# A change to a kernel

A Trainium2 kernel in Tile for eight cores. Each change is traced through the code before it is run; then its result is given, and at the end why.

## The inputs

From the reference program:

~~~python
D_MODEL = 2048
BATCH = 1
SEQ = 128
DEPTH = 2
DEC_BATCH = 1
DEC_SEQ = 512
PAST_LEN = 128
GRID_W = 64
N_DIR = 2
EPS = 1e-6
ROPE_BASE = 10000.0
GLA_HEADS = 6
GLA_DK = 64
GLA_DV = 128
GLA_WIDTH = GLA_HEADS * GLA_DV
GLA_QK_WIDTH = GLA_HEADS * GLA_DK
GLA_LORA = 16
GLA_CHUNK = 64
GLA_GATE_NORM = 16.0
GLA_LOG_DECAY_MIN = -1.0
CM_GROUPS = 4
CM_GROUP_DIM = 128
CM_WIDTH = CM_GROUPS * CM_GROUP_DIM
CM_CHUNK = 128
RW_HEADS = 12
RW_HEAD_DIM = 64
RW_WIDTH = RW_HEADS * RW_HEAD_DIM
RW_DECAY_LORA = 64
RW_ICLR_LORA = 64
RW_GN_EPS = 64e-5
MIX_WIDTH = GLA_WIDTH + CM_WIDTH + RW_WIDTH
SPLIT_SIZES = (GLA_QK_WIDTH, GLA_QK_WIDTH, GLA_WIDTH, GLA_WIDTH, GLA_LORA,
               CM_WIDTH, CM_WIDTH, CM_WIDTH,
               RW_WIDTH, RW_WIDTH, RW_WIDTH, RW_WIDTH, RW_DECAY_LORA, RW_ICLR_LORA)
IN_WIDTH = 7056
kernel_name = 'hybrid_gla_chunkmlp_rwkv7_dit_step'
_first_inputs = setup_float32
_narrow_inputs = setup_float32
~~~

The reference program's inputs, by name, type and shape, before any split over the cores:

~~~text
x_prompt: bfloat16 [1, 128, 2048]
x_sample: bfloat16 [1, 512, 2048]
state_gla: bfloat16 [1, 2, 2, 6, 64, 128]
state_rwkv: bfloat16 [1, 2, 2, 12, 64, 64]
c: bfloat16 [1, 2048]
c_ctx: bfloat16 [2048]
w_mod: bfloat16 [2, 2048, 6144]
b_mod: bfloat16 [2, 6144]
norm_w: bfloat16 [2, 2048]
w_in: bfloat16 [2, 2048, 7056]
w_out: bfloat16 [2, 2048, 2048]
gla_a2: bfloat16 [2, 2, 16, 384]
gla_a_bias: bfloat16 [2, 2, 384]
gla_norm_w: bfloat16 [2, 768]
cm_norm_w: bfloat16 [2, 512]
cm_ws: bfloat16 [2, 4, 128, 128]
cm_bs: bfloat16 [2, 4, 128]
rw_w0: bfloat16 [2, 2, 768]
rw_w2: bfloat16 [2, 2, 64, 768]
rw_a0: bfloat16 [2, 2, 768]
rw_a2: bfloat16 [2, 2, 64, 768]
rw_kk: bfloat16 [2, 768]
rw_ka: bfloat16 [2, 768]
rw_rk: bfloat16 [2, 12, 64]
rw_gn_w: bfloat16 [2, 768]
final_norm_w: bfloat16 [2048]
~~~

## The kernel

This version passes the check below. Parts that the changes do not touch are left out, as marked.

~~~python
import numpy as np
import ml_dtypes
from contextlib import ExitStack
from concourse import mybir
import concourse.bass as bass
ACT = mybir.ActivationFunctionType
ALU = mybir.AluOpType
BF = mybir.dt.bfloat16
F32 = mybir.dt.float32
I32 = mybir.dt.int32
NCORE = 8
T = 640
NT = 5
NCH = 10
C0 = float(np.exp(-0.5))
SEGS = ((0, 0, 128), (1, 128, 640))
def input_shard_spec():
    return {}
def _consts():
    p = np.arange(128)
    q = p % 64
    b = p // 64
# ... lines 23 to 46 left out
    mm = m % 64
# ... lines 48 to 72 left out
    return arr.astype(ml_dtypes.bfloat16), off
def kernel(tc, ins, outs):
    with ExitStack() as es:
        _build(es, tc, ins, outs)
def _build(es, tc, ins, outs):
    nc = tc.nc
    es.enter_context(nc.allow_low_precision(reason="bf16 data"))
    GR = [list(range(NCORE))]
# ... lines 81 to 94 left out
    def tab(vals):
        e = vals[0]
        slope = vals[1] - vals[0]
        if slope:
            e = e + slope * pid
        for j in range(1, 8):
            d = vals[j] - vals[j - 1] - slope
            if d:
                e = e + d * ((pid + (8 - j)) >> 3)
        return nc.s_assert_within(e, min(vals), max(vals), skip_runtime_bounds_check_because="a table over the 8 core indices") if not isinstance(e, int) else e
    def PB(w="R"):
        return pb.tile([128, 1024], F32, name="pb" + w)
    def PS(dt=F32):
        return psm.tile([128, 512 if dt == F32 else 1024], dt, name="pst")
    def V(t, lo, n):
        return t[:, lo:lo + n]
    mm = nc.tensor.matmul
    arr, off = _consts()
    cdram = nc.inline_tensor(arr)
    CW = arr.shape[1]
    C = cst.tile([128, CW], BF, name="C")
    CE = off["tri"][0]
    nc.sync.dma_start(out=C[:, 0:CE], in_=cdram[:, 0:CE])
    def cc_(k, lo=0, n=None):
        o, w = off[k]
        return C[:, o + lo:o + (w if n is None else lo + n)]
# ... lines 121 to 129 left out
    MK = cst.tile([128, 4], F32, name="MK")
    nc.sync.dma_start(out=MK[:], in_=mkd[bass.ds(pid, 1), :, :].rearrange("a p c -> (a p) c"))
    R = list(range(8))
# ... lines 133 to 137 left out
    prm = cst.tile([128, 128], BF, name="prm")
    nc.vector.memset(prm[:], 0.0)
    ROW = {}
    rr = [0]
    def addrow(name, n, at=None):
        if at is not None:
            rr[0] = at
        ROW[name] = rr[0]
        rr[0] += n
        return ROW[name]
    def load_wmod(l, parts, r_=None):
        v = ins["w_mod"][l].rearrange("(kt p) n -> p kt n", p=128)
        r_ = {} if r_ is None else r_
        for s in parts:
            t = wm_p.tile([128, 16, 256], BF, name="wmod")
            nc.sync.dma_start(out=t[:], in_=v[:, :, bass.ds(256 * pid + 2048 * s, 256)])
            r_[s] = t
        return r_
    def two(v):
        return v.rearrange("r (a n) -> r a n", n=64)
    def pair_rows(v, r0, n):
        w = v.rearrange("r (g n) -> r g n", n=64)
        nc.scalar.dma_start(out=prm[r0:r0 + n, :].rearrange("r (a n) -> r a n", a=2), in_=w[:, bass.ds(pid, 2, step=4), :])
# ... lines 161 to 171 left out
    xin = st.tile([128, 2, T], BF, name="rh")[:].rearrange("p a b -> p (a b)").rearrange("p (t n) -> p t n", t=NT)
# ... lines 173 to 179 left out
        for nm in ("rw_kk", "rw_ka", "rw_gn_w"):
# ... lines 181 to 194 left out
    PR = cst.tile([128, 128], F32, name="PR")
    def prm_t(lo, hi_):
        pp_ = PS(BF)
        nc.tensor.transpose(pp_[:, 0:64], prm[lo:hi_, :], ident[lo:hi_, lo:hi_])
        nc.vector.tensor_copy(PR[:, lo:hi_], pp_[:, 0:64])
    prm_t(0, 64)
    def col(name, i=0):
        r = ROW[name] + i
        return PR[:, r:r + 1]
    t4 = [0, 0, 0, 0, 1, 1, 1, 1]
    oG = [0 if c < 6 else c - 5 for c in R]
    def offs(a, second):
        return tab([a + 64 * c for c in R]), tab(second)
    WSPEC = {
# ... lines 209 to 223 left out
    WORD = ["WA", "LO", "K", "R", "V", "QK", "GV", "RG", "GG"]
    def load_win(l, names, d=None, gate=None):
        v = ins["w_in"][l].rearrange("(kt p) n -> p kt n", p=128)
        d = {} if d is None else d
        for nm in names:
            t = wp.tile([128, 16, 16 if nm == "LO" else 128], BF, name="w" + nm)
# ... lines 230 to 238 left out
    def load_wout(l, gate=None):
        t = wp.tile([128, 8, 2, 256], BF, name="wout")
        v = ins["w_out"][l]
        if gate is not None:
            gate(t)
        cs = bass.ds(256 * pid, 256)
        nc.sync.dma_start(out=t[:, 0:6, 1, :], in_=v[0:768, cs].rearrange("(s p) n -> p s n", p=128))
        nc.sync.dma_start(out=t[:, 6:8, 1, :], in_=v[768:1024, cs].rearrange("(s p) n -> p s n", p=128))
        nc.sync.dma_start(out=t[0:64, :, 0, :], in_=v[1280:1792, cs].rearrange("(s p) n -> p s n", p=64))
        nc.sync.dma_start(out=t[64:128, 0:4, 0, :], in_=v[1024:1280, cs].rearrange("(s p) n -> p s n", p=64))
        nc.sync.dma_start(out=t[64:128, 4:8, 0, :], in_=v[1792:2048, cs].rearrange("(s p) n -> p s n", p=64))
        return t
    def load_small(l, eng):
        d = {}
        W2 = wp2.tile([128, 2, 128], BF, name="W2")
        A2 = wp2.tile([128, 2, 128], BF, name="A2")
# ... lines 255 to 262 left out
        GA2 = wp2.tile([128, 2, 64], BF, name="GA2")
# ... lines 264 to 266 left out
        BSG = wp2.tile([128, 128], BF, name="BSG")
# ... lines 268 to 270 left out
        BSR = wp2.tile([128, 128], BF, name="BSR")
        eng.dma_start(out=BSR[:], in_=ins["cm_bs"][l, gR, :].to_broadcast([128, 128]))
        WS = t1p.tile([128, 2, 128], BF, name="WS")
        eng.dma_start(out=WS[:, 0, :], in_=ins["cm_ws"][l, gG, :, :].rearrange("a i j -> (a i) j"))
        eng.dma_start(out=WS[:, 1, :], in_=ins["cm_ws"][l, gR, :, :].rearrange("a i j -> (a i) j"))
        SI = t1p.tile([128, 2, 128], BF, name="SI")
# ... lines 277 to 280 left out
        SGI = wp2.tile([128, 128], BF, name="SGI")
# ... lines 282 to 286 left out
    def derive(l, d):
        WS, SI, BSG, BSR = d["WS"], d["SI"], d["BSG"], d["BSR"]
        p = PS(BF)
        WST = wp2.tile([128, 2, 128], BF, name="WST")
        for i in range(2):
            nc.tensor.transpose(p[:, i * 128:(i + 1) * 128], WS[:, i, :], ident)
        nc.any.tensor_copy(WST[:].rearrange("p a n -> p (a n)"), p[:, 0:256])
        p = PS(BF)
        for i in range(2):
            nc.tensor.transpose(p[:, i * 128:(i + 1) * 128], SI[:, i, :], ident)
        SIT = wp2.tile([128, 2, 128], BF, name="SIT")
        nc.any.tensor_copy(SIT[:].rearrange("p a n -> p (a n)"), p[:, 0:256])
        PC = wp2.tile([128, 16], F32, name="PC")
        ka = col("rw_ka", l)
        nc.vector.tensor_scalar(PC[:, 0:1], ka, 0.5, None, ALU.mult)
        nc.vector.tensor_scalar(PC[:, 1:2], ka, -0.5, 1.0, ALU.mult, ALU.add)
        for d_ in range(2):
            nc.vector.tensor_scalar(PC[:, 2 + d_:3 + d_], col("rw_a0", 2 * l + d_), 0.5, None, ALU.mult)
        nc.vector.tensor_tensor(PC[:, 4:5], col("rw_gn_w", l), MK[:, 0:1], ALU.mult)
        nc.vector.tensor_tensor(PC[:, 5:6], col("cmR", l), MK[:, 1:2], ALU.mult)
        nc.vector.tensor_tensor(PC[:, 6:7], col("gla_norm", l), MK[:, 2:3], ALU.mult)
        nc.vector.tensor_tensor(PC[:, 7:8], col("cmG", l), MK[:, 3:4], ALU.mult)
        RKB = wp2.tile([128, 128], BF, name="RKB")
        nc.vector.tensor_tensor(PC[:, 8:9], col("rw_rk", l), MK[:, 0:1], ALU.mult)
        nc.vector.tensor_scalar(RKB[:], cc_("bo"), PC[:, 8:9], None, ALU.mult)
        nc.vector.tensor_scalar(BSG[:], BSG[:], MK[:, 3:4], None, ALU.mult)
        nc.vector.tensor_scalar(BSR[:], BSR[:], MK[:, 1:2], None, ALU.mult)
        d.update(WST=WST, SIT=SIT, PC=PC, RKB=RKB)
    xT = cst.tile([128, 2, T], F32, name="xT")
# ... lines 316 to 321 left out
    sc_t = cst.tile([128, 32], F32, name="sc_t")
    nc.scalar.activation(sc_t[:], PR[:, cr:cr + 32], ACT.Tanh, scale=0.5)
    nc.vector.tensor_scalar(sc_t[:], sc_t[:], 0.5, 0.5, ALU.mult, ALU.add)
    SC = cst.tile([128, 2, 16], BF, name="SC")
    nc.vector.tensor_tensor(SC[:].rearrange("p a k -> p (a k)"), sc_t[:], PR[:, cr:cr + 32], ALU.mult)
    MOD = [cst.tile([128, 6, 2], F32, name=f"mod{l}") for l in range(2)]
    def modulation(l, wmod, parts):
        M = MOD[l]
        for s in parts:
            p = PS()
            for j in range(2):
                for kt in range(16):
                    mm(p[:, 2 * j:2 * j + 2], lhsT=wmod[s][:, kt, j * 128:(j + 1) * 128], rhs=SC[:, :, kt],
                       start=kt == 0, stop=kt == 15)
            bm = ROW["b_mod"] + 6 * l + 2 * s
            nc.vector.tensor_tensor(M[:, 2 * s:2 * s + 2, :], p[:, 0:4].rearrange("p (b c) -> p b c", c=2),
                                    PR[:, bm:bm + 2].unsqueeze(2).to_broadcast([128, 2, 2]), ALU.add)
            if s == 1:
                for j in range(2):
                    nw = col("norm_w", 2 * l + j)
                    nc.vector.tensor_scalar(M[:, 2 + j, :], M[:, 2 + j, :], 1.0, nw, ALU.add, ALU.mult)
        return M
    def rsqrt_small(ps, n, scale, eps, op=ALU.add):
        xs = tp.tile([128, 10], F32, name="rs_x")
        it = tp.tile([128, 10], I32, name="rs_i")
        y = tp.tile([128, 10], F32, name="rs_y")
        tt = tp.tile([128, 10], F32, name="rs_t")
        nc.vector.tensor_scalar(xs[:, 0:n], ps, scale, eps, ALU.mult, op)
        nc.vector.tensor_scalar(it[:, 0:n], xs[:, 0:n].bitcast(I32), 1, None, ALU.logical_shift_right)
        nc.vector.tensor_scalar(y[:, 0:n].bitcast(I32), it[:, 0:n], -1.0, float(0x5F3759DF), ALU.mult, ALU.add)
        nc.vector.tensor_scalar(xs[:, 0:n], xs[:, 0:n], -0.5, None, ALU.mult)
        for _ in range(2):
            nc.vector.tensor_tensor(tt[:, 0:n], y[:, 0:n], y[:, 0:n], ALU.mult)
            nc.vector.tensor_tensor(tt[:, 0:n], tt[:, 0:n], xs[:, 0:n], ALU.mult)
            nc.vector.scalar_tensor_tensor(y[:, 0:n], tt[:, 0:n], 1.5, y[:, 0:n], ALU.add, ALU.mult)
        return y
    def rsqrt_act(ps, n, scale, eps_ap):
        xs = tp.tile([128, 10], F32, name="rq_x")
        y = tp.tile([128, 10], F32, name="rq_y")
        nc.scalar.activation(xs[:, 0:n], ps, ACT.Sqrt, scale=scale, bias=eps_ap)
        nc.vector.reciprocal(y[:, 0:n], xs[:, 0:n])
        return y
    def stats(pieces, nh, rhs_n):
        p = PS()
        for t in range(NT):
            for i, (sq, rhs) in enumerate(pieces):
                mm(p[:, t * nh:(t + 1) * nh], lhsT=sq[:, t * 128:(t + 1) * 128], rhs=rhs,
                   start=i == 0, stop=i == len(pieces) - 1)
        return p[:, 0:NT * nh]
    def bcast(y, nh, which="R"):
        w = 128 // nh
        yb_ = tp.tile([128, 10], BF, name="ybf")
        nc.vector.tensor_copy(yb_[:, 0:NT * nh], y[:, 0:NT * nh])
        p = PB(which)
        for t in range(NT):
            for h in range(nh):
                mm(p[h * w:(h + 1) * w, t * 128:(t + 1) * 128], lhsT=yb_[:, t * nh + h:t * nh + h + 1].to_broadcast([128, w]),
                   rhs=ident, start=True, stop=True)
        return p[:, 0:T]
    def gather(dst, src, pat, tag):
        with tc.collective(replica_groups=GR, shared_outs=[dst], sems=1) as cc:
            (recv,) = cc.sems
            inc = cc.remote_dma_broadcast_einops(dst, src, remote_sem=recv, repeat=pat)
            cc.wait_inc(recv, inc, acquire=[dst])
    def rms(tag):
        sq = [sb("xsq0"), sb("xsq1")]
        for j in range(2):
            nc.scalar.activation(sq[j], xT[:, j, :], ACT.Square)
        p = stats([(sq[0], cc_("ones", 0, 1)), (sq[1], cc_("ones", 0, 1))], 1, 1)
        mine = tp.tile([128, NT], F32, name="ssm")
        every = tp.tile([128, 8, NT], F32, name="sse")
        nc.vector.tensor_copy(mine[:], p)
        gather(every[:], mine[:], "R p j -> S p R j", tag)
        tot = tp.tile([128, NT], F32, name="sst")
        nc.vector.tensor_reduce(tot[:], every[:].rearrange("p r j -> p j r"), mybir.AxisListType.X, ALU.add)
        y = rsqrt_act(tot[:], NT, 1.0 / 2048.0, EPS[:, 0:1])
        return bcast(y, 1), tot
    MT = cst.tile([128, 2, NCH, 128], BF, name="MT")
    nc.gpsimd.memset(MT[:], 0.0)
    ZB = cst.tile([128, 128], BF, name="ZB")
    nc.gpsimd.memset(ZB[:], 0.0)
    SH = cst.tile([128, 2, 80], BF, name="SH")
# ... lines 404 to 406 left out
    EPS = cst.tile([128, 2], F32, name="EPS")
    nc.gpsimd.memset(EPS[:, 0:1], 1e-6)
    nc.gpsimd.memset(EPS[:, 1:2], 64e-5)
    lnq = cst.tile([128, 1], F32, name="lnq")
    nc.gpsimd.memset(lnq[:], float(np.log(0.125)))
    def make_h(l, M, gate1=None, gate2=None):
        hT = big.tile([128, 8, 2, T], BF, name="xch")
        bc, tot = rms(f"r{l}")
        if gate1 is not None:
            gate1(tot)
        h = st.tile([128, 2, T], BF, name="OM")
        for j in range(2):
            tmp = sb("htmp", dt=F32)
            nc.vector.tensor_tensor(tmp[:], xT[:, j, :], bc, ALU.mult)
            for cd, a, b in SEGS:
                if j == 0:
                    nc.scalar.activation(h[:, j, a:b], tmp[:, a:b], ACT.Identity, scale=M[:, 2 + j, cd:cd + 1],
                                         bias=M[:, j, cd:cd + 1])
                else:
                    nc.vector.tensor_scalar(h[:, j, a:b], tmp[:, a:b], M[:, 2 + j, cd:cd + 1], M[:, j, cd:cd + 1],
                                            ALU.mult, ALU.add)
        with tc.collective(replica_groups=GR, shared_outs=[hT[:]], sems=2) as cc:
            for j in range(2):
                cc.remote_dma_broadcast_einops(hT[:, :, j, :], h[:, j, :], remote_sem=cc.sems[j], repeat="R p f -> S p R f")
            for j in range(2):
                cc.wait_inc(cc.sems[j], 16, acquire=[hT[:, :, j, :]])
        if gate2 is not None:
            gate2(h)
        return hT
    KTO = list(range(0, 16, 2)) + list(range(1, 16, 2))
    def gproj(hT, w, n, which):
        p = PB(which)
        for i, kt in enumerate(KTO):
            for a, b in ((0, 512), (512, T)):
                mm(p[0:n, a:b], lhsT=w[:, kt, 0:n], rhs=hT[:, kt // 2, kt % 2, a:b], start=i == 0, stop=i == 15)
            if i % 4 == 3:
                yield
        return p[0:n, 0:T]
    def shp(t, shape):
        if len(shape) == 2:
            return t[:]
        if len(shape) == 3:
            return t[:].rearrange("p (a b) -> p a b", a=shape[1])
        return t[:].rearrange("p (a b c) -> p a b c", a=shape[1], b=shape[2])
    def sb(name, shape=(128, T), dt=BF):
        if dt == F32:
            return shp(rf.tile([128, T], F32, name="rf"), shape)
        return shp(roR.tile([128, T], BF, name="roR"), shape)
    def sg(name, shape=(128, T)):
        return shp(roG.tile([128, T], BF, name="roG"), shape)
    def sk(name, shape=(128, T), dt=BF):
        return st.tile(list(shape), dt, name=name)
    def acp(out, in_):
        nc.scalar.activation(out, in_, ACT.Copy)
    def vcp(out, in_):
        nc.vector.tensor_copy(out, in_)
    ps_ = [slice(0, 64), slice(64, 128)]
    tri = [cc_("tri", 256 * d, 256) for d in range(2)]
    def silu_gate(p, tg, g, o):
        nc.scalar.activation(tg, p, ACT.Tanh, scale=0.5)
        nc.scalar.activation(g, p, ACT.Copy, scale=0.5)
        nc.vector.scalar_tensor_tensor(o, tg, 1.0, g, ALU.add, ALU.mult)
    def cm(vT, sqs, wst, bs, nw, rows, vcols, vt, out, u):
        p = PS(BF)
        for t in range(NT):
            nc.tensor.transpose(p[:, t * 128:(t + 1) * 128], vT[:, t * 128:(t + 1) * 128], ident)
        y = rsqrt_small(stats(sqs, 1, 1), NT, 1.0 / 128.0, 1e-6)
        nc.vector.tensor_tensor(vt, p[:, 0:T].rearrange("p (t n) -> p t n", n=128),
                                y[:, 0:NT].unsqueeze(2).to_broadcast([128, NT, 128]), ALU.mult)
        yield
        p = PB("G")
        for t in range(NT):
            mm(p[rows, t * 128:(t + 1) * 128], lhsT=vt[:, t, vcols], rhs=wst, start=True, stop=True)
        nc.vector.scalar_tensor_tensor(out[rows, :].rearrange("p (t n) -> p t n", n=128),
                                       p[rows, 0:T].rearrange("p (t n) -> p t n", n=128), nw[rows, :],
                                       bs[rows, :].unsqueeze(1).to_broadcast([bs[rows, :].shape[0], NT, 128]),
                                       ALU.mult, ALU.add)
        nc.vector.tensor_tensor(out[rows, :], out[rows, :], u[rows, :], ALU.mult)
        yield
    hi = slice(64, 128)
    def layer(l, hT, W, S, M, wout, wm, wm_next, S_next):
        PC = S["PC"]
        OMT = sk("OM", (128, 2, T))
        OM = [OMT[:, 0, :], OMT[:, 1, :]]
        SM = sk("SM", (128, 256))
        k, r, v, kkn, bon, rg = sk("k"), sk("r"), sk("v"), sk("kkn"), sk("bon"), sk("rg")
        ALS = sk("ALS", (128, 2, T))
        box = {}
        def run(g):
            while True:
                try:
                    next(g)
                except StopIteration as e:
                    return e.value
        def glgen():
            p = yield from gproj(hT, W["QK"], 128, "G")
            yield
            qk = sk("qk")
            acp(qk[:], p)
            p = PB("G")
            for t in range(NT):
                mm(p[:, t * 128:(t + 1) * 128], lhsT=ALS[0:17, 1, t * 128:(t + 1) * 128],
                   rhs=S["GA2"][0:17].rearrange("p d n -> p (d n)"), start=True, stop=True)
            yield
            ez = sg("ez")
            nc.scalar.activation(ez[:], p[:, 0:T], ACT.Exp, scale=-1.0)
            nc.scalar.activation(ez[:], ez[:], ACT.Ln, bias=1.0)
            la = sg("la", (128, NT, 128))
            nc.vector.tensor_scalar(la.rearrange("p t n -> p (t n)"), ez[:], -1.0 / 16.0, -1.0, ALU.mult, ALU.max)
            yield
            p = yield from gproj(hT, W["GV"], 128, "G")
            yield
            gv = sk("gv")
            acp(gv[:], p)
            VG = sg("VG", (128, NT, 128))
            p = PB("G")
            for t in range(NT):
                for d in range(2):
                    mm(p[ps_[d], t * 128:(t + 1) * 128], lhsT=la[:, t, d * 64:(d + 1) * 64], rhs=tri[d][:, 0:128],
                       start=True, stop=True)
            yield
            eb, enb = sg("eb"), sg("enb")
            eg = sk("eg", (128, NCH), F32)
            pv = p[:, 0:T].rearrange("p (c i) -> p c i", i=64)
            for d in range(2):
                nc.scalar.activation(eg[ps_[d], :], pv[ps_[d], :, 63 if d == 0 else 0], ACT.Exp)
            nc.scalar.activation(eb[:], p[:, 0:T], ACT.Exp, bias=lnq[:])
            nc.scalar.activation(enb[:], p[:, 0:T], ACT.Exp, scale=-1.0)
            p = PS(BF)
            for t in range(NT):
                nc.tensor.transpose(p[:, t * 128:(t + 1) * 128], gv[:, t * 128:(t + 1) * 128], ident)
            vcp(VG.rearrange("p t n -> p (t n)"), p[:, 0:T])
            yield
            qkt = []
            for e_, r_, ex in (("eq", "rq", eb), ("ek", "rk_", enb)):
                t1, t2 = sg("rt1"), sg("rt2")
                p = PB("G")
                for a, b in ((0, 512), (512, T)):
                    mm(p[:, a:b], lhsT=cc_(e_), rhs=qk[:, a:b], start=True, stop=True)
                nc.vector.tensor_tensor(t1[:], p[:, 0:T], cc_("cos"), ALU.mult)
                yield
                p = PB("G")
                for a, b in ((0, 512), (512, T)):
                    mm(p[:, a:b], lhsT=cc_(r_), rhs=qk[:, a:b], start=True, stop=True)
                nc.vector.tensor_tensor(t2[:], p[:, 0:T], cc_("sin"), ALU.mult)
                nc.gpsimd.tensor_tensor(t1[:], t1[:], t2[:], ALU.add)
                nc.gpsimd.tensor_tensor(t1[:], t1[:], ex[:], ALU.mult)
                qkt.append(t1)
                yield
            qt, kg = qkt
            p = yield from gproj(hT, W["RG"], 128, "G")
            yield
            silu_gate(p, sg("rgt"), sg("rgg"), rg[:])
            yield
            p = yield from gproj(hT, W["GG"], 128, "G")
            yield
            gg = sk("gg")
            silu_gate(p, sg("ggt"), sg("ggg"), gg[:])
            yield
            modulation(l, wm, (2,))
            yield
            if wm_next is not None:
                modulation(l + 1, wm_next, (0,))
                yield
            AGm = sg("AGm", (128, 2, NT, 64))
            for d in range(2):
                p = PS()
                for t in range(NT):
                    for q in range(2):
                        cs = slice(t * 128 + q * 64, t * 128 + q * 64 + 64)
                        mm(p[ps_[q], t * 64:(t + 1) * 64], lhsT=kg[ps_[d], cs], rhs=qt[ps_[d], cs], start=True, stop=True)
                nc.vector.tensor_tensor(AGm[:, d], p[:, 0:320].rearrange("p (t n) -> p t n", n=64),
                                        cc_("mask", 320 * d + 64, 64).unsqueeze(1).to_broadcast([128, NT, 64]), ALU.mult)
                yield
            KTT = sg("KTT", (128, NT, 128))
            p = PS(BF)
            for t in range(NT):
                nc.tensor.transpose(p[:, t * 128:(t + 1) * 128], kg[:, t * 128:(t + 1) * 128], ident)
            acp(KTT.rearrange("p t n -> p (t n)"), p[:, 0:T])
            yield
            NG = sk("NG", (128, NCH, 128))
            for q in range(2):
                for t in range(NT):
                    c = 2 * t + q
                    p = PS()
                    mm(p[:, 0:128], lhsT=KTT[ps_[q], t, :], rhs=VG[ps_[q], t, :], start=True, stop=True)
                    nc.scalar.activation(NG[:, c, :], p[:, 0:128], ACT.Copy, scale=eg[:, c:c + 1])
                    if t % 2:
                        yield
            SG = sk("SG", (128, NCH, 128))
            for d in range(2):
                for first, n in ((0, 2), (2, 8)):
# ... lines 599 to 605 left out
                    for i, c in enumerate(order):
# ... lines 607 to 612 left out
                        nc.vector.scalar_tensor_tensor(dst, SG[ps_[d], c, :], eg[ps_[d], c:c + 1], NG[ps_[d], c, :],
                                                       ALU.mult, ALU.add)
                    yield
            og, osq = sg("og"), sg("osq")
            for q in range(2):
                p = PS()
                for t in range(NT):
                    c = 2 * t + q
                    cs = slice(c * 64, c * 64 + 64)
                    po = p[:, t * 64:(t + 1) * 64]
                    mm(po, lhsT=SG[:, c, :], rhs=qt[:, cs], start=True, stop=False)
                    for d in range(2):
                        mm(po, lhsT=VG[ps_[q], t, :], rhs=AGm[ps_[q], d, t, :], start=False, stop=d == 1)
                pv = p[:, 0:320].rearrange("p (t n) -> p t n", n=64)
                vcp(og.rearrange("p (t q n) -> p t q n", q=2, n=64)[:, :, q, :], pv)
                nc.scalar.activation(osq.rearrange("p (t q n) -> p t q n", q=2, n=64)[:, :, q, :], pv, ACT.Square)
                yield
            y = rsqrt_small(stats([(osq, cc_("ones", 0, 1))], 1, 1), NT, 1.0 / 128.0, 1e-6)
            on = sg("on")
            nc.vector.scalar_tensor_tensor(on[:], og[:], PC[:, 6:7], bcast(y, 1, "G"), ALU.mult, ALU.mult)
            yield
            sqv = sg("cms")
            nc.gpsimd.tensor_tensor(sqv[:], qk[:], qk[:], ALU.mult)
            yield
            cmg = sg("cmo")
            yield from cm(qk, [(sqv, cc_("ones", 0, 1))], S["WST"][:, 0, :], S["BSG"], PC[:, 7:8], slice(0, 128),
                          slice(0, 128), sg("cmvt", (128, NT, 128)), cmg, gv)
            nc.vector.tensor_tensor(on[:], on[:], cmg[:], ALU.add)
            nc.vector.tensor_tensor(OM[1], on[:], gg[:], ALU.mult)
            OT = big.tile([128, 8, 2, T], BF, name="xch")
            box["OT"] = OT
            gather(OT[:, :, 1, :], OM[1], "R p f -> S p R f", f"og{l}")
            yield
            sq1, sq2 = sg("cms1"), sg("cms2")
            nc.vector.tensor_tensor(sq1[hi, :], k[hi, :], k[hi, :], ALU.mult)
            nc.vector.tensor_tensor(sq2[hi, :], v[hi, :], v[hi, :], ALU.mult)
            yield
            cmo = sg("cmo2")
            yield from cm(k, [(sq1[hi, :], cc_("ones", 0, 1)[hi, :]), (sq2[hi, :], cc_("ones", 0, 1)[hi, :])],
                          S["WST"][:, 1, :], S["BSR"], PC[:, 5:6], hi, hi, sg("cmvt", (128, NT, 128)), cmo, r)
            box["cmo"] = cmo
            yield
            if wm_next is not None:
                modulation(l + 1, wm_next, (1,))
                yield
                derive(l + 1, S_next)
        gen = glgen()
        def fill(n=1):
            for _ in range(n):
                try:
                    next(gen)
                except StopIteration:
                    return False
            return True
        hs8 = sk("rh", (128, 2, T))[:].rearrange("p a f -> p (a f)").rearrange("p (r a f) -> p r a f", r=8, a=2)
        for j in range(2):
            vcp(hs8[:, :, j, :], hT[:, :, j, bass.ds(80 * pid, 80)])
        with tc.manual_schedule(engines={mybir.EngineType.PE}):
            pw = PS()
            gk, gr = gproj(hT, W["K"], 128, "G"), gproj(hT, W["R"], 128, "R")
            for _ in range(2):
                next(gk)
            def wa(j):
                for kt in range(j, 16, 2):
                    mm(pw[:, 0:80], lhsT=W["WA"][:, kt, :], rhs=hs8[:, kt // 2, kt % 2, :], start=kt == 0, stop=kt == 15)
            wa(0)
            for _ in range(2):
                next(gr)
            wa(1)
            for i, kt in enumerate(KTO):
                mm(pw[0:16, 128:208], lhsT=W["LO"][:, kt, :], rhs=hs8[:, kt // 2, kt % 2, :], start=i == 0, stop=i == 15)
            p = run(gk)
            pr = run(gr)
        nc.scalar.activation(SH[0:64, 0, :], pw[0:64, 0:80], ACT.Tanh)
        vcp(SH[64:128, 1, :], pw[64:128, 0:80])
        vcp(SH[0:16, 1, :], pw[0:16, 128:208])
        gather(ALS[:].rearrange("p a (r f) -> p a r f", r=8), SH[:], "R p a f -> S p a R f", f"sh{l}")
        acp(k[:], p)
        sqk = sb("sqk")
        nc.scalar.activation(sqk[:], p, ACT.Square, scale=col("rw_kk", l))
        nc.vector.tensor_scalar(kkn[:], p, col("rw_kk", l), None, ALU.mult)
        def w2(d):
            p = PB()
            for t in range(NT):
                mm(p[:, t * 128:(t + 1) * 128], lhsT=ALS[0:65, 0, t * 128:(t + 1) * 128], rhs=S["W2"][0:65, d, :],
                   start=True, stop=True)
            tw = sb("tw", dt=F32)
            nc.scalar.activation(tw[:], p[:, 0:T], ACT.Tanh, scale=0.5)
            lw = sb("lw", (128, NT, 128))
            nc.vector.tensor_scalar(lw.rearrange("p t n -> p (t n)"), tw[:], -0.5 * C0, -0.5 * C0, ALU.mult, ALU.add)
            return lw
        def a2(d):
            p = PB()
            for a, b in ((0, 512), (512, T)):
                mm(p[:, a:b], lhsT=S["A2"][64:128, d, :], rhs=ALS[64:128, 1, a:b], start=True, stop=True)
            ti = sb("ti")
            nc.scalar.activation(ti[:], p[:, 0:T], ACT.Tanh, scale=0.5, bias=PC[:, 2 + d:3 + d])
            kf = sb("kf")
            nc.vector.tensor_scalar(kf[:], ti[:], PC[:, 0:1], PC[:, 1:2], ALU.mult, ALU.add)
            nc.vector.tensor_scalar(ti[:], ti[:], -0.5, -0.5, ALU.mult, ALU.add)
            nc.vector.tensor_tensor(kf[:], k[:], kf[:], ALU.mult)
            return ti, kf
        acp(r[:], pr)
        pr = run(gproj(hT, W["V"], 128, "G"))
        LW = [w2(0)]
        IK = [a2(0)]
        y = rsqrt_small(stats([(sqk, cc_("ones2"))], 2, 2), 10, 1.0, 1e-24, ALU.max)
        acp(v[:], pr)
        nc.vector.tensor_tensor(kkn[:], kkn[:], bcast(y, 2), ALU.mult)
        fill(4)
        VT = sk("VT", (128, NT, 128))
        p = PS(BF)
        for t in range(NT):
            nc.tensor.transpose(p[:, t * 128:(t + 1) * 128], v[:, t * 128:(t + 1) * 128], ident)
        acp(VT[:].rearrange("p t n -> p (t n)"), p[:, 0:T])
        AR, BT, KT, EE = [], [], [], []
        ARA = sk("ar", (128, 2, 2, T))
        for d in range(2):
            ti, kd = IK[d]
            lw = LW[d]
            nc.vector.tensor_tensor(ti[:], kkn[:], ti[:], ALU.mult)
            pi = PB()
            for t in range(NT):
                mm(pi[:, t * 128:(t + 1) * 128], lhsT=lw[:, t, :], rhs=tri[d][:, 0:128], start=True, stop=True)
            eL, eN, eP = sb("eL"), sb("eN"), sb("eP")
            ee = sk(f"ee{d}", (128, NCH), F32)
            e0 = 63 if d == 0 else 0
            nc.scalar.activation(eN[:], pi[:, 0:T], ACT.Exp, scale=-1.0)
            nc.scalar.activation(eL[:], pi[:, 0:T], ACT.Exp)
            nc.scalar.activation(ee[:], pi[:, 0:T].rearrange("p (c i) -> p c i", i=64)[:, :, e0], ACT.Exp)
            fill(3)
            pe = PB()
            for t in range(NT):
                mm(pe[:, t * 128:(t + 1) * 128], lhsT=lw[:, t, :], rhs=tri[d][:, 128:256], start=True, stop=True)
            nc.scalar.activation(eP[:], pe[:, 0:T], ACT.Exp)
            ar = ARA[:, d]
            nc.vector.tensor_tensor(ti[:], ti[:], eN[:], ALU.mult)
            kt_ = sb("kt")
            nc.vector.tensor_tensor(kt_[:], kd[:], eN[:], ALU.mult)
            nc.vector.tensor_tensor(ar[:, 1, :], r[:], eL[:], ALU.mult)
            nc.vector.tensor_tensor(ar[:, 0, :], kkn[:], eP[:], ALU.mult)
            AR.append(ar); BT.append(ti); KT.append(kt_); EE.append(ee)
            fill(3)
            if d == 0:
                LW.append(w2(1))
                fill(2)
                IK.append(a2(1))
                fill(2)
        ks = IK[0][1]
        nc.gpsimd.tensor_tensor(ks[:], ks[:], IK[1][1][:], ALU.add)
        nc.gpsimd.tensor_tensor(ks[:], r[:], ks[:], ALU.mult)
        MA = [sk(f"ma{t}", (128, 2, 2, 320)) for t in range(NT)]
        X = [sk(f"x{t}", (128, 4, 128)) for t in range(NT)]
        TOK = [sk(f"tok{t}", (128, 2, 2, 128)) for t in range(NT)]
        TTs = [sk(f"tt{t}", (128, 4, 64)) for t in range(NT)]
        QNs = [sk(f"qn{t}", (128, 4, 2, 64)) for t in range(NT)]
        rh = sk("rh", (128, 2, T))
        def stA(t):
            ts = slice(t * 128, (t + 1) * 128)
            x, tok, ma = X[t], TOK[t], MA[t]
            for d in range(2):
                for h in range(2):
                    hs = ps_[h]
                    p = PS()
                    for q in range(2):
                        c0 = t * 128 + q * 64
                        cs = slice(c0, c0 + 64)
                        po = p[ps_[q], :]
                        mm(po[:, 0:128].rearrange("p (a n) -> p a n", a=2), lhsT=BT[d][hs, cs], rhs=AR[d][hs, :, cs],
                           start=True, stop=True)
                        mm(po[:, 128:256].rearrange("p (a n) -> p a n", a=2), lhsT=KT[d][hs, cs], rhs=AR[d][hs, :, cs],
                           start=True, stop=True)
                        mm(po[:, 256:320], lhsT=AR[d][hs, 0, cs], rhs=BT[d][hs, cs], start=True, stop=True)
                    nc.vector.tensor_tensor(ma[:, d, h, :], p[:, 0:320], cc_("mask", 320 * d, 320), ALU.mult)
                p = PS(BF)
                nc.tensor.transpose(p[:, 0:128], AR[d][:, 0, ts], ident)
                nc.tensor.transpose(p[:, 128:256], BT[d][:, ts], ident)
                nc.tensor.transpose(p[:, 256:384], KT[d][:, ts], ident)
                acp(x[:, 2 * d:2 * d + 2, 0:64], p[:, 0:128].rearrange("p (h n) -> p h n", h=2))
                acp(tok[:, d].rearrange("p a n -> p (a n)"), p[:, 128:384])
            mav = ma[:].rearrange("p d h n -> p (d h) n")
            nc.gpsimd.tensor_tensor(TTs[t][:], mav[:, :, 0:64], cc_("id2").unsqueeze(1).to_broadcast([128, 4, 64]), ALU.add)
        def stV(t):
            p = PS()
            for d in range(2):
                for h in range(2):
                    u = d * 2 + h
                    for q in range(2):
                        mm(p[ps_[q], u * 64:(u + 1) * 64], lhsT=MA[t][ps_[q], d, h, 128:192],
                           rhs=VT[ps_[q], t, h * 64:(h + 1) * 64], start=True, stop=True)
            acp(X[t][:, :, 64:128], p[:, 0:256].rearrange("p (u n) -> p u n", u=4))
        def stR(t, i):
            if i == 1:
                mav = MA[t][:].rearrange("p d h n -> p (d h) n")
                Q = [[mav[ps_[q], u, 256:320] for u in range(4)] for q in range(2)]
                QT = [[mav[ps_[q], u, 0:64] for u in range(4)] for q in range(2)]
            else:
                Q = [[QNs[t][ps_[q], u, 0, :] for u in range(4)] for q in range(2)]
                QT = [[QNs[t][ps_[q], u, 1, :] for u in range(4)] for q in range(2)]
            if i > 1:
                p2 = PS()
                for u in range(4):
                    for q in range(2):
                        mm(p2[ps_[q], u * 64:(u + 1) * 64], lhsT=Q[q][u], rhs=TTs[t][ps_[q], u, :], start=True, stop=True)
            if i < 6:
                p = PS()
                pv = p[:, 0:512].rearrange("p (u a n) -> p u a n", u=4, a=2)
                for u in range(4):
                    for q in range(2):
                        mm(pv[ps_[q], u, 0, :], lhsT=QT[q][u], rhs=Q[q][u], start=True, stop=True)
                        if i < 5:
                            mm(pv[ps_[q], u, 1, :], lhsT=Q[q][u], rhs=QT[q][u], start=True, stop=True)
                if i < 5:
                    acp(QNs[t][:].rearrange("p u a n -> p (u a n)"), p[:, 0:512])
                else:
                    acp(QNs[t][:, :, 0, :], pv[:, :, 0, :])
            if i > 1:
                tt = TTs[t][:].rearrange("p u n -> p (u n)")
                nc.vector.tensor_tensor(tt, p2[:, 0:256], tt, ALU.add)
        def stX(t):
            p = PS()
            for u in range(4):
                for q in range(2):
                    mm(p[ps_[q], u * 128:(u + 1) * 128], lhsT=TTs[t][ps_[q], u, :], rhs=X[t][ps_[q], u, :], start=True, stop=True)
            acp(X[t][:].rearrange("p u n -> p (u n)"), p[:, 0:512])
        def stM(t):
            p = PB("R")
            pv = p[:].rearrange("p (q a d n) -> p q a d n", q=2, a=4, d=2)
            for q in range(2):
                for d in range(2):
                    for h in range(2):
                        u = 2 * d + h
                        mm(pv[ps_[h], q, 0, d, :], lhsT=X[t][ps_[q], u, 0:64], rhs=MA[t][ps_[q], d, h, 64:128], start=True, stop=True)
                        mm(pv[ps_[h], q, 1, d, :], lhsT=X[t][ps_[q], u, 0:64], rhs=TOK[t][ps_[q], d, 0, h * 64:(h + 1) * 64],
                           start=True, stop=True)
            ts = slice(t * 128, t * 128 + 128)
            for d in range(2):
                nc.vector.tensor_tensor(rh[:, d, ts].rearrange("p (q n) -> p q n", q=2), pv[:, :, 0, d, :],
                                        AR[d][:, 1, ts].rearrange("p (q n) -> p q n", q=2), ALU.add)
            for h in range(2):
                nc.vector.tensor_tensor(MT[ps_[h], :, 2 * t:2 * t + 2, h * 64:(h + 1) * 64].rearrange("p d q n -> p q d n"),
                                        pv[ps_[h], :, 1], cc_("id2")[ps_[h], :].unsqueeze(1).unsqueeze(1).to_broadcast([64, 2, 2, 64]),
                                        ALU.add)
        torder = [0, 1, 4, 2, 3]
        stages = [stA, stV] + [(lambda t, i=i: stR(t, i)) for i in range(1, 7)] + [stX, stM]
        for s_ in range(NT + len(stages) - 1):
            for j in range(NT):
                g = s_ - j
                if 0 <= g < len(stages):
                    stages[g](torder[j])
                    fill(1)
        p = PB()
        for a, b in ((0, 512), (512, T)):
            mm(p[:, a:b], lhsT=S["RKB"][:], rhs=ks[:, a:b], start=True, stop=True)
        nc.vector.tensor_tensor(bon[:], v[:], p[:, 0:T], ALU.mult)
        ypt = PB("R")
        yp = [ypt[:, 0:512], ypt[:, 512:1024]]
        for q in range(2):
            mm(yp[q][:, 0:320], lhsT=ZB[:], rhs=cc_("cos", 0, 320), start=True, stop=False)
            for t in range(NT):
                for d in range(2):
                    for h in range(2):
                        ph = yp[q][ps_[h], t * 64:(t + 1) * 64]
                        mm(ph, lhsT=X[t][ps_[q], 2 * d + h, 64:128], rhs=MA[t][ps_[q], d, h, 64:128], start=False, stop=False)
                        mm(ph, lhsT=VT[ps_[q], t, h * 64:(h + 1) * 64], rhs=MA[t][ps_[q], d, h, 192:256],
                           start=False, stop=False)
        def inter(c):
            cs = slice(c * 64, c * 64 + 64)
            for d in range(2):
                mm(yp[c % 2][:, (c // 2) * 64:(c // 2) * 64 + 64], lhsT=SS[:, d, c, :], rhs=rh[:, d, cs],
                   start=False, stop=d == 1 and c < 2)
        SS = sk("SS", (128, 2, NCH, 128))
        SF = sk("SF", (128, 2, 128))
        for d in range(2):
            for first, n in ((0, 2), (2, 8)):
                order = list(range(first, first + n))
# ... lines 889 to 894 left out
        def sstep(d, c, dst):
            t, q = c // 2, c % 2
            p = PS()
            mm(p[:, 0:128], lhsT=ZB[:], rhs=ZB[:], start=True, stop=False)
            for h in range(2):
                po = p[ps_[h], h * 64:(h + 1) * 64]
                mm(po, lhsT=TOK[t][ps_[q], d, 0, h * 64:(h + 1) * 64], rhs=X[t][ps_[q], 2 * d + h, 64:128],
                   start=False, stop=False)
                mm(po, lhsT=TOK[t][ps_[q], d, 1, h * 64:(h + 1) * 64], rhs=VT[ps_[q], t, h * 64:(h + 1) * 64],
                   start=False, stop=False)
            mm(p[:, 0:128], lhsT=MT[:, d, c, :], rhs=SS[:, d, c, :], start=False, stop=True)
            nc.vector.tensor_scalar(dst, p[:, 0:128], EE[d][:, c:c + 1], None, ALU.mult)
        for d in range(2):
# ... lines 908 to 913 left out
        for i in range(7):
# ... lines 915 to 918 left out
            if i >= 3:
                for c in ([5, 6] if i == 3 else [8 - i, 3 + i]):
                    if c >= 2 and c <= 9 and c not in done:
                        done.add(c)
                        inter(c)
        for c in range(10):
            if c not in done:
                inter(c)
        dum = tp.tile([128, 1], F32, name="dum")
        nc.scalar.activation(dum[:], EE[0][:, 0:1], ACT.Sqrt)
        p = PS(BF)
        for d in range(2):
            nc.tensor.transpose(p[:, d * 128:(d + 1) * 128], SF[:, d, :], ident)
        for h in range(2):
            acp(SM[ps_[h], 0:128].rearrange("p (d n) -> p d n", d=2),
                p[ps_[h], 0:256].rearrange("p (d n) -> p d n", d=2)[:, :, h * 64:(h + 1) * 64])
        while fill(1):
            pass
        nc.gpsimd.tensor_tensor(bon[hi, :], bon[hi, :], box["cmo"][hi, :], ALU.add)
        yb = sb("yb")
        for q in range(2):
            (acp if q else vcp)(yb.rearrange("p (t q n) -> p t q n", q=2, n=64)[:, :, q, :],
                                yp[q][:, 0:320].rearrange("p (t n) -> p t n", n=64))
        yc, ysq = sb("yc"), sb("ysq")
        pc = [PS(), PS()]
        for e in range(2):
            mm(pc[e][:, 0:320], lhsT=cc_("cent"), rhs=yb[:, 320 * e:320 * e + 320], start=True, stop=True)
        for e in range(2):
            vcp(yc[:, 320 * e:320 * e + 320], pc[e][:, 0:320])
            nc.scalar.activation(ysq[:, 320 * (1 - e):320 * (1 - e) + 320], pc[1 - e][:, 0:320], ACT.Square)
        y = rsqrt_act(stats([(ysq, cc_("ones2"))], 2, 2), 10, 1.0 / 64.0, EPS[:, 1:2])
        yn = sb("yn")
        nc.vector.scalar_tensor_tensor(yn[:], yc[:], PC[:, 4:5], bcast(y, 2), ALU.mult, ALU.mult)
        nc.vector.tensor_tensor(yn[:], yn[:], bon[:], ALU.add)
        nc.vector.tensor_tensor(OM[0], yn[:], rg[:], ALU.mult)
        OT = box["OT"]
        gather(OT[:, :, 0, :], OM[0], "R p f -> S p R f", f"or{l}")
        SA = sk("ar", (128, 2, 2, T))[:].rearrange("p a b c -> p (a b c)")[:, 0:2048].rearrange("p (r n) -> p r n", r=8)
        gather(SA, SM[:], "R p n -> S p R n", f"s{l}")
        for d in range(2):
            nc.sync.dma_start(out=outs[3][0, l, d, 0:8].rearrange("h v k -> v h k"), in_=SA[0:64, :, d * 64:(d + 1) * 64])
            nc.sync.dma_start(out=outs[3][0, l, d, 8:12].rearrange("h v k -> v h k"), in_=SA[64:128, 4:8, d * 64:(d + 1) * 64])
            nc.sync.dma_start(out=outs[2][0, l, d].rearrange("h k v -> k h v"), in_=SA[ps_[d], 0:6, 128:256])
        pp = [PB("R"), PB("G")]
        for sl, j in ((1, 0), (1, 1), (0, 0), (0, 1)):
            for kt in range(8):
# ... lines 965 to 974 left out
    def gate1(t):
        vcp(C[0:1, CE:CE + 1], t[0:1, 0:1])
        nc.sync.dma_start(out=C[:, CE:CW], in_=cdram[:, CE:CW])
        load_win(0, WORD[:2], win0)
    def gate2(h):
        load_win(0, WORD[2:], win0, lambda t: vcp(t[0:1, 0, 0:128:64], h[0:1, 1, T - 2:T]) if t.shape[2] > 16 else None)
        late["wout0"] = load_wout(0)
        load_wmod(0, (2,), wmod0)
        load_wmod(1, (0,), wmod1)
        late["S1"] = load_small(1, nc.sync)
        load_wmod(1, (1,), wmod1)
        late["win1"] = load_win(1, WORD)
        load_wmod(1, (2,), wmod1)
# ... lines 988 to 991 left out
    def gate3(h):
        late["wout1"] = load_wout(1, lambda t: vcp(t[:, :, :, 0], h[:, 1, T - 16:T].rearrange("p (a b) -> p a b", a=8)))
# ... lines 994 to 1005 left out
    YA = big.tile([128, 8, NT, 256], BF, name="xch")
# ... lines 1007 to 1011 left out
~~~

## The check

Each version is built for the chip and then run in the instruction-level simulator with its race detector on. The run must end, and the outputs must be finite and agree with the reference within bounds. A version can fail by a data race, a semaphore race, a deadlock, NaN or inf, wrong values, a read of memory that it has not written, or a refusal by the build. The simulator fills memory that was never written with NaN and refuses most reads of bytes that still belong to an earlier tile. Tile gives a tile its slot at its first write; tiles of one tag take their slots in the order in which the code first writes them, while other ready work may be reordered; a deadlock over slots is found when the kernel is built. The race detector takes semaphore waits and drains, with what follows from them, as order. Queue order serves between TensorE's matmuls and transposes, except in the row-tile case below; on another engine it does not order a compute instruction's write after an earlier compute instruction's read, whatever the distance. It also counts as data races, when nothing orders them, two engines on one PSUM bank and 32-partition quadrant, reads included; two matmuls from different row tiles of one tiling mode into one bank and quadrant; and two Pool instructions in which different Q7 cores both read or both write the same 16 partitions, the cores being counted from each operand's start partition. A wait on an engine's compute instruction covers its earlier compute instructions. Most reads of SBUF or PSUM bytes last written under another tensor's name are refused, padding included.

## Change 1, to the kernel above

~~~diff
--- before.py
+++ after.py
@@ -434,12 +434,19 @@
             gate2(h)
         return hT
     KTO = list(range(0, 16, 2)) + list(range(1, 16, 2))
-    def gproj(hT, w, n, which):
+    def after(ins, anchor):
+        if anchor:
+            tc.add_manual_dep(ins.ins, anchor[-1].ins.name,
+                              mybir.DependencyInfo(mybir.DependencyClass.NoSync, mybir.DependencyReason.DATA),
+                              reason="spread over the solve")
+    def gproj(hT, w, n, which, step=4, anchor=()):
         p = PB(which)
         for i, kt in enumerate(KTO):
             for a, b in ((0, 512), (512, T)):
-                mm(p[0:n, a:b], lhsT=w[:, kt, 0:n], rhs=hT[:, kt // 2, kt % 2, a:b], start=i == 0, stop=i == 15)
-            if i % 4 == 3:
+                m_ = mm(p[0:n, a:b], lhsT=w[:, kt, 0:n], rhs=hT[:, kt // 2, kt % 2, a:b], start=i == 0, stop=i == 15)
+                if i % step == 0 and a == 0:
+                    after(m_, anchor)
+            if i % step == step - 1:
                 yield
         return p[0:n, 0:T]
     def shp(t, shape):
@@ -554,15 +561,6 @@
                 qkt.append(t1)
                 yield
             qt, kg = qkt
-            p = yield from gproj(hT, W["RG"], 128, "G")
-            yield
-            silu_gate(p, sg("rgt"), sg("rgg"), rg[:])
-            yield
-            p = yield from gproj(hT, W["GG"], 128, "G")
-            yield
-            gg = sk("gg")
-            silu_gate(p, sg("ggt"), sg("ggg"), gg[:])
-            yield
             modulation(l, wm, (2,))
             yield
             if wm_next is not None:
@@ -638,6 +636,9 @@
             yield from cm(qk, [(sqv, cc_("ones", 0, 1))], S["WST"][:, 0, :], S["BSG"], PC[:, 7:8], slice(0, 128),
                           slice(0, 128), sg("cmvt", (128, NT, 128)), cmg, gv)
             nc.vector.tensor_tensor(on[:], on[:], cmg[:], ALU.add)
+            while not box.get("GG"):
+                next(rgn, None)
+                yield
             nc.vector.tensor_tensor(OM[1], on[:], gg[:], ALU.mult)
             OT = big.tile([128, 8, 2, T], BF, name="xch")
             box["OT"] = OT
@@ -656,7 +657,16 @@
                 modulation(l + 1, wm_next, (1,))
                 yield
                 derive(l + 1, S_next)
+        gg = sk("gg")
+        anchor = []
+        def rgen():
+            for nm, o in (("GG", gg), ("RG", rg)):
+                p = yield from gproj(hT, W[nm], 128, "R", 2, anchor)
+                yield
+                silu_gate(p, sb("sgt"), sb("sgg"), o[:])
+                box[nm] = True
         gen = glgen()
+        rgn = rgen()
         def fill(n=1):
             for _ in range(n):
                 try:
@@ -813,15 +823,16 @@
                 p2 = PS()
                 for u in range(4):
                     for q in range(2):
-                        mm(p2[ps_[q], u * 64:(u + 1) * 64], lhsT=Q[q][u], rhs=TTs[t][ps_[q], u, :], start=True, stop=True)
+                        m_ = mm(p2[ps_[q], u * 64:(u + 1) * 64], lhsT=Q[q][u], rhs=TTs[t][ps_[q], u, :], start=True, stop=True)
             if i < 6:
                 p = PS()
                 pv = p[:, 0:512].rearrange("p (u a n) -> p u a n", u=4, a=2)
                 for u in range(4):
                     for q in range(2):
-                        mm(pv[ps_[q], u, 0, :], lhsT=QT[q][u], rhs=Q[q][u], start=True, stop=True)
+                        m_ = mm(pv[ps_[q], u, 0, :], lhsT=QT[q][u], rhs=Q[q][u], start=True, stop=True)
                         if i < 5:
                             mm(pv[ps_[q], u, 1, :], lhsT=Q[q][u], rhs=QT[q][u], start=True, stop=True)
+                anchor.append(m_)
                 if i < 5:
                     acp(QNs[t][:].rearrange("p u a n -> p (u a n)"), p[:, 0:512])
                 else:
@@ -836,31 +847,34 @@
                     mm(p[ps_[q], u * 128:(u + 1) * 128], lhsT=TTs[t][ps_[q], u, :], rhs=X[t][ps_[q], u, :], start=True, stop=True)
             acp(X[t][:].rearrange("p u n -> p (u n)"), p[:, 0:512])
         def stM(t):
-            p = PB("R")
-            pv = p[:].rearrange("p (q a d n) -> p q a d n", q=2, a=4, d=2)
             for q in range(2):
+                p = PS()
+                pv = p[:, 0:256].rearrange("p (a d n) -> p a d n", a=2, d=2)
                 for d in range(2):
                     for h in range(2):
                         u = 2 * d + h
-                        mm(pv[ps_[h], q, 0, d, :], lhsT=X[t][ps_[q], u, 0:64], rhs=MA[t][ps_[q], d, h, 64:128], start=True, stop=True)
-                        mm(pv[ps_[h], q, 1, d, :], lhsT=X[t][ps_[q], u, 0:64], rhs=TOK[t][ps_[q], d, 0, h * 64:(h + 1) * 64],
+                        mm(pv[ps_[h], 0, d, :], lhsT=X[t][ps_[q], u, 0:64], rhs=MA[t][ps_[q], d, h, 64:128], start=True, stop=True)
+                        mm(pv[ps_[h], 1, d, :], lhsT=X[t][ps_[q], u, 0:64], rhs=TOK[t][ps_[q], d, 0, h * 64:(h + 1) * 64],
                            start=True, stop=True)
-            ts = slice(t * 128, t * 128 + 128)
-            for d in range(2):
-                nc.vector.tensor_tensor(rh[:, d, ts].rearrange("p (q n) -> p q n", q=2), pv[:, :, 0, d, :],
-                                        AR[d][:, 1, ts].rearrange("p (q n) -> p q n", q=2), ALU.add)
-            for h in range(2):
-                nc.vector.tensor_tensor(MT[ps_[h], :, 2 * t:2 * t + 2, h * 64:(h + 1) * 64].rearrange("p d q n -> p q d n"),
-                                        pv[ps_[h], :, 1], cc_("id2")[ps_[h], :].unsqueeze(1).unsqueeze(1).to_broadcast([64, 2, 2, 64]),
-                                        ALU.add)
+                c = 2 * t + q
+                cs = slice(c * 64, c * 64 + 64)
+                nc.vector.tensor_tensor(rh[:, :, cs], pv[:, 0], ARA[:, :, 1, cs], ALU.add)
+                for h in range(2):
+                    nc.vector.tensor_tensor(MT[ps_[h], :, c, h * 64:(h + 1) * 64], pv[ps_[h], 1],
+                                            cc_("id2")[ps_[h], :].unsqueeze(1).to_broadcast([64, 2, 64]), ALU.add)
         torder = [0, 1, 4, 2, 3]
         stages = [stA, stV] + [(lambda t, i=i: stR(t, i)) for i in range(1, 7)] + [stX, stM]
+        nst = 0
         for s_ in range(NT + len(stages) - 1):
             for j in range(NT):
                 g = s_ - j
                 if 0 <= g < len(stages):
                     stages[g](torder[j])
+                    nst += 1
+                    if nst >= 14 and nst % 2 == 0:
+                        next(rgn, None)
                     fill(1)
+        run(rgn)
         p = PB()
         for a, b in ((0, 512), (512, T)):
             mm(p[:, a:b], lhsT=S["RKB"][:], rhs=ks[:, a:b], start=True, stop=True)
~~~

### Trace

1. Hunks in order.
 - `after` adds a manual NoSync edge. `gproj` gains `step` and `anchor`.
 - `glgen` loses the RG and GG projections (tag pbG, tag roG, tile `gg`).
 - `glgen` gains `while not box.get("GG")` before `OM[1]`.
 - `gg`, `anchor` and `rgen` are created in `layer`. `rgen` uses tag pbR and two `sb` tiles (tag roR) per projection.
 - `stR` records `m_` and appends it to `anchor`.
 - `stM` takes one `PS` bank per q in place of one two-bank `PB("R")`.
 - The solve loop steps `rgn` from the 14th stage on, and `run(rgn)` follows the loop.

2. `after`: could the edge point backwards and close a cycle? The call is `add_manual_dep(ins.ins, anchor[-1].ins.name, ...)`: the new matmul is first, the older `stR` matmul second. The programming model describes `issue_after(ins)` as adding an edge to `ins` from each later instruction, so "from" is the dependent. The edge says new after old, and both are on TensorE, where NoSync suffices. With the default `anchor=()`, `if anchor:` is false, so the K, R, V, QK and GV projections get no edge. Closed.

3. `gproj` with `step=2`: i runs 0..15 and yields fall at i = 1, 3, ..., 15, eight in all. `start=i == 0` and `stop=i == 15` are unchanged. Columns 0:512 and 512:640 lie in the two banks of the 4096-byte tile. Other matmuls interleave on PE, but none writes those banks while the tile lives, provided no other pbR tile shares the slot. Tag pbR is therefore traced next.

4. Is another `PB("R")` first written while `rgen` holds one? In the loop, `stA`, `stV`, `stR` and `stX` use `PS`, and `stM` now uses `PS`. `glgen` uses `PB("G")`, `bcast(y, 1, "G")`, and `PB("G")` inside `cm`. Before the loop, `w2`, `a2`, `pi`, `pe` and `bcast(y, 2)` use pbR. After it, `run(rgn)` precedes `p = PB()` and `ypt = PB("R")`. The question becomes whether `glgen` steps `rgn` early.

5. Count of `glgen` yields before the GG wait at layer 0: QK 5, GA2 1, la 1, GV 5, decay 1, VG 1, rope 4, giving 18. Modulation 2 gives 20, AGm 2 gives 22, KTT 1, NG 4 gives 27. The SG yields stand once per (d, segment), 4, giving 31. og 2, on 1, sqv 1, cm 2 give 37. Fills before the loop: 4 + (3+3) + (2+2) + (3+3) = 20. The wait is thus entered on the 38th fill, the 18th of the loop. Layer 1 has one yield fewer. Tag pbR stays in sequence.

6. `rgen` trips. Stages accumulate 1, 3, 6, 10, 15 by s_ = 4. At nst = 14 the first `next(rgn)` runs, and `anchor` already holds entries, since `stR(0, 1)` runs at s_ = 2. GG takes eight yields and one more, and the tenth step emits `silu_gate`, sets `box["GG"]` and enters RG. From nst = 18 `glgen` adds steps of its own. Nineteen even values from 14 to 50 plus those steps finish both projections or nearly so, and `run(rgn)` ends the rest; on an exhausted generator it returns at once. Neither generator can re-enter itself, since `rgen` never calls `fill`. The wait loop ends because each pass steps `rgn`.

7. Does `gg` resolve? The assignment inside `glgen` is removed, so the name is free there and bound by `gg = sk("gg")` before `gen = glgen()`. Bytes: `silu_gate(..., o[:])` writes all 640 columns of `gg` in code before `box["GG"]` permits `nc.vector.tensor_tensor(OM[1], on[:], gg[:], ALU.mult)`. `rg` is written by the end of `run(rgn)`, ahead of `tensor_tensor(OM[0], yn[:], rg[:], ...)`. Closed by those lines.

8. Tag roR: could the four new tiles find no slot? The tenth step comes after nst = 15, where `stA` has been traced for all five t, so every reader of the BT and KT tiles precedes them in code. The sum tile `ks` stays live until the `RKB` matmuls. Earlier, at the second `kt_`, ti0, kf0, kt0, ti1, kf1 and eN are all needed with `kt_` itself, seven slots. The new pair beside `ks` needs three, four more at most if BT and KT still drain. The pair is freed by the DVE write of `o`, which needs no later roR tile. No cycle.

9. Tag xch: `OT` may now be written in code before the last RG matmuls read `hT`. If the two shared one slot, the `gather` write would wait for `hT` to be released. Those matmuls need only `hT`, `W["RG"]`, the pbR tile freed by GG's `silu_gate`, and an older `stR` matmul; none needs `OT`. As ready work they can go ahead. With separate slots the question vanishes. The pool's count is left out, but neither case closes a cycle.

10. W tiles: layer 1's `load_win(1, WORD)` may wait for layer 0's RG and GG reads, which now come later. Those reads depend on no load placed behind it on the sync queue: `wmod1[1]` is issued before `win1`, and `wmod1[2]` serves layer 1. The order GG before RG concerns separate tags. Closed.

11. `stM` shapes. `pv = p[:, 0:256]` becomes [128, 2, 2, 64]. Outputs `pv[ps_[h], 0, d, :]` and `pv[ps_[h], 1, d, :]` are [64, 64], 256 fp32 columns or 1024 bytes of a bank. Reads: `pv[:, 0]` and `ARA[:, :, 1, cs]` are both [128, 2, 64], with cs = (2t+q)·64, which equals the old ts offset plus 64q. `MT[ps_[h], :, c, ...]`, `pv[ps_[h], 1]` and the broadcast `id2` are [64, 2, 64]. For t = 0, c = 0 and 1; for t = 4, c = 8 and 9. `AR[d]` is `ARA[:, d]`, so values are the same. One PSUM input per DVE operation is legal.

12. Do two row tiles now meet in one bank? The rows come from `X[t][ps_[q], ...]`, and each q has its own `PS` tile, so a bank sees one row tile and two column tiles. The PSUM page warns about different row tiles in one bank and quadrant; the per-q tile avoids that. Reuse of a slot follows the DVE reads that release it, and those follow the matmuls. Every group is `start=True, stop=True` alone, so cleared bits hurt nothing.

13. `stR`: `m_` is bound for every i < 6 before `anchor.append(m_)`, and i = 6 appends nothing. The flags and operands are untouched.

14. Forecast: no certain fault was found. The riskiest new access is RG's matmul stream in the pbR banks beside the solve, closed by `p = PS()` in `stM` and by `run(rgn)` before `p = PB()`. A slot deadlock over left-out pool sizes is the residual risk; a pass is expected.

Verdict before the run: it passes the check (chance of passing: 83 in 100).

### Result

The version passed the check.

## Why change 1 passed

A near version read memory that it had not written, or went out of bounds:

~~~text
concourse.bass_interp.WorkerFailure: Worker process crashed during simulation: 1 (exit code 1), 2 (exit code 1), 3 (exit code 1), 4 (exit code 1), 5 (exit code 1), 6 (exit code 1), 7 (exit code 1), 8 (exit code 1)
Worker 1 raised RuntimeError: Attempt to read data for sbuf tensor gg_480 (id: 87) accessed memory that's uninitialized
(The other workers' errors are in this exception's `raised`, and on stderr.)
~~~

From that version to this one:

~~~diff
--- before.py
+++ after.py
@@ -637,4 +637,7 @@
                           slice(0, 128), sg("cmvt", (128, NT, 128)), cmg, gv)
             nc.vector.tensor_tensor(on[:], on[:], cmg[:], ALU.add)
+            while not box.get("GG"):
+                next(rgn, None)
+                yield
             nc.vector.tensor_tensor(OM[1], on[:], gg[:], ALU.mult)
             OT = big.tile([128, 8, 2, T], BF, name="xch")
@@ -662,4 +665,5 @@
                 yield
                 silu_gate(p, sb("sgt"), sb("sgg"), o[:])
+                box[nm] = True
         gen = glgen()
         rgn = rgen()
~~~

The place most easily broken is `nc.vector.tensor_tensor(OM[1], on[:], gg[:], ALU.mult)`. The change moves the writer of `gg` out of `glgen` into `rgen`, a generator stepped at its own pace, so Python trace order decides whether the read or the write comes first.

By the printed yields, at layer 0 the 38th fill reaches this point. Twenty fills precede the solve loop, so it is the loop's 18th, when `rgn` has been stepped only at nst = 14, 16 and 18. `silu_gate` for GG is in the tenth step.

The near version lacks `while not box.get("GG"):` with `next(rgn, None)` and `box[nm] = True`; its run stopped with "sbuf tensor gg_480" read uninitialized. The tensor is named by the message. The reader is this multiply, the only printed read of `gg`: the left-out lines of `layer` are traced before the wait or after `run(rgn)`, so the added lines could not have mended a read there.

The deciding rule comes from the Tile description (dependencies are tracked through tile access history) and the checker's refusal of unwritten bytes: a read traced before its write has no writer to wait for. With the loop, the tenth step falls inside the fill at nst = 22 and the read is traced at nst = 23, after all 640 columns of `gg` have a traced writer.

The near version's effect on a chip was not run.

The trace in hindsight. Step 7 decided it: it put the write of `gg` before `box["GG"]` lets the multiply through, the ordering whose absence broke the near version. Steps 5 and 6 recount correctly: 37 yields, 20 earlier fills, ten steps to `silu_gate`, nineteen even values. Step 14 ranked RG's matmul stream as riskiest; the near run shows the `gg` read was at least as exposed.

The count in step 5 rests partly on left-out lines inside the SG loops. Steps 8 to 10 rest on unprinted pool sizes, and step 10 also on left-out `load_win` lines. The pass settles that no slot deadlock arises, and that the manual edges of step 2 close no cycle in this build.

To carry over. When a tile's writer moves into a separately stepped generator, count the steps of both generators and check that the write is traced before the first read, or that a loop forces it, because a read traced first gets no dependency on the later write.
